# A change to a kernel

A Trainium2 kernel in raw Bass. Each change is traced through the code before it is run; then its result is given, and at the end why.

## The inputs

From the reference program:

~~~python
D_MODEL = 1024
BATCH = 1
SEQ = 512
DEPTH = 2
N_MIXERS = 2
N_POOL_LAYERS = (DEPTH + 1) // 2
N_SGU_LAYERS = DEPTH // 2
POOL_WINDOWS = (2, 4, 8, 16)
POOL_GROUPS = 4
POOL_WIDTH = D_MODEL
POOL_GROUP_DIM = POOL_WIDTH // POOL_GROUPS
SGU_CHUNK = 128
SGU_HEADS = 4
SGU_WIDTH = 2 * D_MODEL
SGU_HEAD_DIM = SGU_WIDTH // SGU_HEADS
N_EXPERTS = 64
TOP_K = 8
N_GROUPS = 8
TOPK_GROUPS = 4
EXPERT_DIM = D_MODEL // 4
SHARED_DIM = EXPERT_DIM
ROUTED_SCALE = 2.5
EXPERT_BLOCK = 128
DEEPNORM_ALPHA = (2 * DEPTH) ** 0.25
DEEPNORM_BETA = (8 * DEPTH) ** -0.25
LN_EPS = 1e-5
kernel_name = "hybrid_pool_sgu_moe_deepnorm"
_drawn_inputs = setup_inputs
def setup_inputs(seed: int = 0) -> dict:
    key = jax.random.key(seed)
    keys = iter(jax.random.split(key, 32))
    def nrm(shape, scale):
        return jax.random.normal(next(keys), shape, jnp.float32) * scale
    beta = DEEPNORM_BETA
    return {
        "x": nrm((BATCH, SEQ, D_MODEL), 1.0),
        "pool_w_in": nrm((N_POOL_LAYERS, D_MODEL, POOL_WIDTH), D_MODEL ** -0.5),
        "pool_w_grp": nrm((N_POOL_LAYERS, POOL_GROUPS, POOL_GROUP_DIM, POOL_GROUP_DIM), POOL_GROUP_DIM ** -0.5),
        "pool_scale": 1.0 + nrm((N_POOL_LAYERS, POOL_WIDTH), 0.1),
        "pool_w_out": nrm((N_POOL_LAYERS, POOL_WIDTH, D_MODEL), beta * POOL_WIDTH ** -0.5),
        "sgu_w_in": nrm((N_SGU_LAYERS, D_MODEL, 2 * SGU_WIDTH), D_MODEL ** -0.5),
        "sgu_b_in": nrm((N_SGU_LAYERS, 2 * SGU_WIDTH), 0.02),
        "sgu_ln_g": 1.0 + nrm((N_SGU_LAYERS, SGU_WIDTH), 0.1),
        "sgu_ln_b": nrm((N_SGU_LAYERS, SGU_WIDTH), 0.02),
        "sgu_w_s": nrm((N_SGU_LAYERS, SGU_HEADS, SGU_CHUNK, SGU_CHUNK), SGU_CHUNK ** -0.5),
        "sgu_b_s": 1.0 + nrm((N_SGU_LAYERS, SGU_HEADS, SGU_CHUNK), 0.1),
        "sgu_w_out": nrm((N_SGU_LAYERS, SGU_WIDTH, D_MODEL), beta * SGU_WIDTH ** -0.5),
        "ln_mix_g": 1.0 + nrm((DEPTH, D_MODEL), 0.1),
        "ln_mix_b": nrm((DEPTH, D_MODEL), 0.02),
        "moe_w_router": nrm((DEPTH, D_MODEL, N_EXPERTS), D_MODEL ** -0.5),
        "moe_router_bias": nrm((DEPTH, N_EXPERTS), 0.01),
        "moe_w_gate": nrm((DEPTH, N_EXPERTS, D_MODEL, EXPERT_DIM), D_MODEL ** -0.5),
        "moe_w_up": nrm((DEPTH, N_EXPERTS, D_MODEL, EXPERT_DIM), D_MODEL ** -0.5),
        "moe_w_down": nrm((DEPTH, N_EXPERTS, EXPERT_DIM, D_MODEL), beta * EXPERT_DIM ** -0.5),
        "moe_sh_gate": nrm((DEPTH, D_MODEL, SHARED_DIM), D_MODEL ** -0.5),
        "moe_sh_up": nrm((DEPTH, D_MODEL, SHARED_DIM), D_MODEL ** -0.5),
        "moe_sh_down": nrm((DEPTH, SHARED_DIM, D_MODEL), beta * SHARED_DIM ** -0.5),
        "ln_ffn_g": 1.0 + nrm((DEPTH, D_MODEL), 0.1),
        "ln_ffn_b": nrm((DEPTH, D_MODEL), 0.02),
    }
def setup_inputs(seed=0):
    import zlib
    import numpy as np
    out = dict(_drawn_inputs(seed))
    spreads = {}
    factors = {'sgu_b_in': 3.479, 'sgu_ln_b': 4.292}
    for name, (base, spread) in spreads.items():
        noise = np.random.default_rng([zlib.crc32(name.encode()), seed]).standard_normal(out[name].shape)
        drawn = base * np.exp(spread * noise) if base else spread * noise
        out[name] = __import__('jax').numpy.asarray(drawn.astype(out[name].dtype))
    for name, factor in factors.items():
        out[name] = (out[name] * factor).astype(out[name].dtype)
    return out
~~~

## The kernel

This version passes the check below. Parts that the changes do not touch are left out, as marked.

~~~python
from contextlib import ExitStack
import concourse.bass as bass
from concourse import mybir
ALU = mybir.AluOpType
ACT = mybir.ActivationFunctionType
AX = mybir.AxisListType
F32 = mybir.dt.float32
U32 = mybir.dt.uint32
I32 = mybir.dt.int32
P = 128
BANK = 512
CAP = 112
RING = 12
WAYS = 4
LATE = 8192
LN_EPS = 1e-5
ROUTED_SCALE = 2.5
WINDOWS = (2, 4, 8, 16)
def count(i, r, div=1, mul=1):
    return i * (mul // div) + mul * (r // div)
def wait(eng, sem, value):
    if isinstance(value, int) and value <= 0:
        return
    eng.wait_ge(sem, value)
def hybrid_trunk(nc, x, pool_w_in, pool_w_grp, pool_scale, pool_w_out, sgu_w_in, sgu_b_in, sgu_ln_g, sgu_ln_b,
                 sgu_w_s, sgu_b_s, sgu_w_out, ln_mix_g, ln_mix_b, moe_w_router, moe_router_bias, moe_w_gate,
                 moe_w_up, moe_w_down, moe_sh_gate, moe_sh_up, moe_sh_down, ln_ffn_g, ln_ffn_b, out):
    _, S, D = x.shape
    DEPTH, E, _, F = moe_w_gate.shape
    T = S // P
    K = D // P
    J = F // P
    TOP = 8
    NG = 8
    EG = E // NG
    TOPG = 4
    SW = sgu_w_in.shape[2] // 2
    KS = SW // P
    HEADS = sgu_w_s.shape[1]
    ALPHA = (2 * DEPTH) ** 0.25
    HALF = D // 2
    PASSES = -(-S // CAP)
    assert D == 1024 and S == 512 and F == 256 and E == 64 and SW == 2048 and RING == 3 * WAYS
    UNIT = 2 * D
    MIX_UNITS = (4 + 1 + 4 + 3, 8 + 8 + 8 + 3)
    MIX_BASE = (0, MIX_UNITS[0] + 3 * E)
    MOE_BASE = (MIX_UNITS[0], MIX_BASE[1] + MIX_UNITS[1])
    x1_dram = [nc.dram_tensor(f"mixed_rows_{l}", [S, D], F32, kind="Internal").ap() for l in range(DEPTH)]
    picked_dram = [nc.dram_tensor(f"picked_rows_{l}", [S * TOP, D], F32, kind="Internal").ap() for l in range(DEPTH)]
    with ExitStack() as ctx:
        def sb(name, shape, dt=F32):
            return ctx.enter_context(nc.sbuf_tensor(name, shape, dt))
        def sem(name):
            return ctx.enter_context(nc.semaphore(name))
        ps = [ctx.enter_context(nc.psum_tensor(f"ps{i}", [P, BANK], F32)) for i in range(8)]
# ... lines 56 to 59 left out
        before = sb("before", [P, P])
# ... lines 61 to 77 left out
        WORK = 18432
        work = sb("work", [P, WORK])
        def area(at, *dims):
            n = 1
            for d in dims:
                n *= d
            assert at + n <= WORK
            v = work[:, at:at + n]
            if len(dims) == 2:
                v = v.rearrange("p (a b) -> p a b", a=dims[0])
            if len(dims) == 3:
                v = v.rearrange("p (a b c) -> p a b c", a=dims[0], b=dims[1])
            return v, at + n
        gain_shift, end = area(0, 2, D)
        ZP = 16 + S
# ... lines 93 to 105 left out
        xg, at = area(end, 2, D)
# ... lines 107 to 117 left out
        scores, r_at = area(at, T, E)
# ... lines 119 to 142 left out
        dve_step = sem("dve_step")
        act_step = sem("act_step")
        out_stored = sem("out_stored")
        o_step = sem("o_step")
        pool_step = sem("pool_step")
        z_ps, z_sb, pooled_ok, grp_ps, grp_sb = map(sem, ("z_ps", "z_sb", "pooled_ok", "grp_ps", "grp_sb"))
        bias_in = [sem("bias_in0"), sem("bias_in1")]
        v_ps, v_add, v_sb, v_var, v_std, v_ok = map(sem, ("v_ps", "v_add", "v_sb", "v_var", "v_std", "v_ok"))
        ws_in, ws_cut, ws_ps, ws_ok, wsum_ps, wsum_ok = map(sem, ("ws_in", "ws_cut", "ws_ps", "ws_ok", "wsum_ps", "wsum_ok"))
        u_ps, u_sb, sp_ps, gated_ok = map(sem, ("u_ps", "u_sb", "sp_ps", "gated_ok"))
        names = ("mix_ps mix_res "
                 "x1_stored slots_ok logit_ps score_ok chosen_ok pos_ps table_ok zeroed shg_ps sh_sil_ok sh_h_ok shy_ps base_ok "
                 "onehot_ok idx_ps idx_ok gath0 gath1 t_ps xgt_a xgt_b h_ps silu_ok h_ok y_ps ya yb scat0 scat1 "
                 "rows0 rows1 rows2 rows3 rows_used "
                 "o_w o_onehot o_idx_ps o_idx o_gath o_t o_xgt_a o_xgt_b o_h o_silu o_hok o_y o_ya o_yb o_scat o_done").split()
        L = [{n: sem(f"{n}_{l}") for n in names} for l in range(DEPTH)]
        norm_var, norm_std, norm_done = map(sem, ("norm_var", "norm_std", "norm_done"))
        x_turned, xT_a, xT_b = map(sem, ("x_turned", "xT_a", "xT_b"))
        def landed_count(n):
            return 16 * (n // RING + 1)
        def expert_unit(l, i, r, k):
            n = MOE_BASE[l] + 3 * r + k
            return n % RING, i * 4 + landed_count(n)
        def gate_up_view(place):
            return ring[:, place, :].rearrange("p (c f) -> p c f", c=K)
        def down_view(place):
            return ring[:, place, :].rearrange("p (j d) -> p j d", j=J)
        block = ctx.enter_context(nc.Block())
        @block.sync
        def _(sp):
# ... lines 173 to 208 left out
            def load_expert(l, i, r):
                e = i + r
                for k, w in enumerate((moe_w_gate, moe_w_up, moe_w_down)):
                    place, _ = expert_unit(l, 0, r, k)
                    src = w[l, bass.ds(e, 1)].rearrange("o (p c) f -> p (o c f)", p=P)
                    sp.dma_start(ring[:, place, :], src).then_inc(landed[place], 16)
            for l in range(DEPTH):
# ... lines 216 to 231 left out
                with sp.Fori(1, E // WAYS) as body:
                    i = body * WAYS
                    for r in range(WAYS):
                        sp.wait_ge(s["h_ps"], count(i, r) - WAYS + 1)
                        sp.wait_ge(s["y_ps"], count(i, r) - WAYS + 1)
                        load_expert(l, i, r)
                sp.wait_ge(s["table_ok"], 2)
                n_most = sp.value_load(most_i[0:1, 0:1], min_val=0, max_val=S)
                with sp.If(n_most > CAP):
                    sp.wait_ge(s["y_ps"], E)
                    with sp.Fori(0, E) as e:
                        n_e = sp.value_load(counts_i[0:1, bass.ds(e, 1)], min_val=0, max_val=S)
                        with sp.If(n_e > CAP):
                            for k, w in enumerate((moe_w_gate, moe_w_up, moe_w_down)):
                                src = w[l, bass.ds(e, 1)].rearrange("o (p c) f -> p (o c f)", p=P)
                                sp.dma_start(ring[:, k, :], src).then_inc(s["o_w"], 16)
                            sp.wait_ge(s["o_y"], e * (PASSES - 1) + (PASSES - 1))
                            sp.sem_inc(o_step, 1)
                        with sp.Else():
                            sp.sem_inc(s["o_w"], 48)
                            sp.nop()
# ... lines 253 to 260 left out
        def _(pool):
# ... lines 262 to 277 left out
            gp.iota(tok_id[:, :], pattern=[[P, T]], base=-LATE, channel_multiplier=1,
                    allow_small_or_imprecise_dtypes=True).then_inc(consts, 1)
            gp.iota(tok_row[:, :], pattern=[[P * TOP, T]], base=-LATE, channel_multiplier=TOP,
                    allow_small_or_imprecise_dtypes=True).then_inc(consts, 1)
            gp.iota(edge, pattern=[[0, len(WINDOWS)], [1, 16]], base=1, channel_multiplier=0,
                    allow_small_or_imprecise_dtypes=True).then_inc(consts, 1)
            last_token = pool.to_reg(S - 1)
            last_row = pool.to_reg(S * TOP - 1)
            def load_gain_shift(g, b):
                pool.dma_start(gain_shift[:, 0, :], g.partition_broadcast(P)).then_inc(gain_in, 16)
                pool.dma_start(gain_shift[:, 1, :], b.partition_broadcast(P)).then_inc(gain_in, 16)
            def gather(s, i, r):
                e = count(i, r)
                pool.wait_ge(s["idx_ok"], e * 2 + 2)
                wait(pool, s["t_ps"], e - 1)
                b = r % 2
                pool.sem_inc(pool_step, 1)
                pool.indirect_dma_start(
                    out=xg[0:CAP, b, :], out_offset=None, in_=x1_dram[l][:, :],
                    in_offset=bass.IndirectOffsetOnAxis(ap=idx[r % 4][0:CAP, 0:1], axis=0),
                    bounds_check=last_token, oob_is_err=False).then_inc((s["gath0"], s["gath1"])[b], 16)
            def scatter(s, i, r):
                e = count(i, r)
                pool.wait_ge(s["ya"], e + 1)
                pool.wait_ge(s["yb"], e + 1)
                b = r % 2
                pool.sem_inc(pool_step, 1)
                pool.indirect_dma_start(
                    out=picked_dram[l][:, :],
                    out_offset=bass.IndirectOffsetOnAxis(ap=idx[r % 4][0:CAP, 1:2], axis=0),
                    in_=y_sb[0:CAP, b, :], in_offset=None,
                    bounds_check=last_row, oob_is_err=False).then_inc((s["scat0"], s["scat1"])[b], 16)
            for l in range(DEPTH):
# ... lines 311 to 329 left out
                for t in range(T):
                    pool.wait_ge(norm_done, 2 * l * T + t + 1)
                    pool.dma_start(x1_dram[l][t * P:(t + 1) * P, :], x_tok[:, t, :]).then_inc(s["x1_stored"], 16)
                load_gain_shift(ln_ffn_g[l], ln_ffn_b[l])
                gp.memset(xg[:, :, :], 0.0).then_inc(s["zeroed"], 1)
                gp.iota(slot_no, pattern=[[1, CAP]], base=0, channel_multiplier=0,
                        allow_small_or_imprecise_dtypes=True).then_inc(s["slots_ok"], 1)
                pool.wait_ge(s["zeroed"], 1)
                pool.wait_ge(s["x1_stored"], 16 * T)
                for i in range(-3, WAYS):
                    gather(s, 0, i + 3)
# ... lines 341 to 352 left out
                with pool.If(n_most > CAP):
                    pool.wait_ge(s["scat0"], 8 * E)
                    pool.wait_ge(s["scat1"], 8 * E)
                    with pool.Fori(0, E) as e:
                        n_e = pool.value_load(counts_i[0:1, bass.ds(e, 1)], min_val=0, max_val=S)
                        with pool.If(n_e > CAP):
                            for p in range(PASSES - 1):
                                q = e * (PASSES - 1) + p
                                pool.wait_ge(s["o_idx"], q * 2 + 2)
                                pool.sem_inc(pool_step, 1)
                                pool.indirect_dma_start(
                                    out=xg[0:CAP, 0, :], out_offset=None, in_=x1_dram[l][:, :],
                                    in_offset=bass.IndirectOffsetOnAxis(ap=idx[0][0:CAP, 0:1], axis=0),
                                    bounds_check=last_token, oob_is_err=False).then_inc(s["o_gath"], 16)
                                pool.wait_ge(s["o_ya"], q + 1)
                                pool.wait_ge(s["o_yb"], q + 1)
                                pool.sem_inc(pool_step, 1)
                                pool.indirect_dma_start(
                                    out=picked_dram[l][:, :],
                                    out_offset=bass.IndirectOffsetOnAxis(ap=idx[0][0:CAP, 1:2], axis=0),
                                    in_=y_sb[0:CAP, 0, :], in_offset=None,
                                    bounds_check=last_row, oob_is_err=False).then_inc(s["o_scat"], 16)
                                pool.wait_ge(s["o_scat"], q * 16 + 16)
                        with pool.Else():
                            pool.sem_inc(s["o_gath"], 16 * (PASSES - 1))
                            pool.sem_inc(s["o_scat"], 16 * (PASSES - 1))
                        pool.nop()
                with pool.Else():
                    pool.nop()
                pool.sem_inc(s["o_done"], 1)
        @block.scalar
        def _(act):
            sc = nc.scalar
            chain = [0]
            def link(ins):
                chain[0] += 1
                ins.then_inc(act_step, 1)
                act.wait_ge(act_step, chain[0])
# ... lines 391 to 399 left out
            SMALL_ALL = 16 * (5 + DEPTH)
            def turn(q):
                for t in range(T):
                    act.wait_ge(x_turned, q * T + t + 1)
                    sc.activation(xT[:, 0:4, t * P:(t + 1) * P],
                                  ps[4 + 2 * (t % 2)][:, :].rearrange("p (c n) -> p c n", c=4), ACT.Copy).then_inc(xT_a, 1)
            def norm(q, tiles=range(T)):
                for t in tiles:
                    act.wait_ge(norm_var, q * T + t + 1)
                    if q == 0 and t == 0:
                        act.wait_ge(consts, 11)
                    sc.activation(std[:, t:t + 1], mv[:, t, 1:2], ACT.Sqrt, bias=eps[:, 0:1]).then_inc(norm_std, 1)
            def silu(s, i, r):
                e = count(i, r)
                act.wait_ge(s["h_ps"], e + 1)
                wait(act, s["h_ok"], e - 1)
                sc.activation(sil[:, r % 2, :], ps[r % 2][:, 0:J * CAP], ACT.Silu).then_inc(s["silu_ok"], 1)
            def xgt_half(s, i, r):
                e = count(i, r)
                act.wait_ge(s["t_ps"], e + 1)
                wait(act, s["h_ps"], e - 1)
                sc.activation(xgT[:, r % 2, 0:4, :], ps[4][:, 0:4 * CAP].rearrange("p (c n) -> p c n", c=4),
                              ACT.Copy).then_inc(s["xgt_a"], 1)
            def y_half(s, i, r):
                e = count(i, r)
                act.wait_ge(s["y_ps"], e + 1)
                act.wait_ge(s["idx_ok"], e * 2 + 2)
                wait(act, (s["scat0"], s["scat1"])[r % 2], count(i, r, 2, 16))
                sc.activation(y_sb[0:CAP, r % 2, 0:HALF], ps[2][0:CAP, :], ACT.Copy,
                              scale=gate_col[r % 4][0:CAP, 0:1]).then_inc(s["ya"], 1)
            for l in range(DEPTH):
# ... lines 431 to 449 left out
                else:
# ... lines 451 to 459 left out
                    for j in range(KS):
                        if j == 1:
                            for t in range(T):
                                act.wait_ge(v_var, t + 1)
                                sc.activation(std[:, t:t + 1], mv[:, t, 1:2], ACT.Sqrt, bias=eps[:, 0:1]).then_inc(v_std, 1)
                        act.wait_ge(u_ps, j + 1)
                        if j == 0:
                            act.wait_ge(ws_ps, 1)
                        sc.activation(gT[:, j, :], ps[4 + j % 2][:, :], ACT.Gelu_apprx_tanh,
                                      bias=sgu_cols[:, 0, j:j + 1]).then_inc(u_sb, 1)
                norm(2 * l)
                turn(2 * l + 1)
                act.wait_ge(s["logit_ps"], 1)
                sc.activation(scores.rearrange("p t e -> p (t e)"), ps[6][:, 0:T * E], ACT.Sigmoid).then_inc(s["score_ok"], 1)
                act.wait_ge(s["shg_ps"], 1)
                for j in range(J):
                    sc.activation(sh_sil[:, j, :], ps[j][:, :], ACT.Silu).then_inc(s["sh_sil_ok"], 1)
                for i in range(-3, WAYS):
                    if i >= -1:
# ... lines 479 to 496 left out
                with act.If(n_most > CAP):
                    with act.Fori(0, E) as e:
                        n_e = act.value_load(counts_i[0:1, bass.ds(e, 1)], min_val=0, max_val=S)
                        with act.If(n_e > CAP):
                            for p in range(PASSES - 1):
                                q = e * (PASSES - 1) + p
                                act.wait_ge(s["o_t"], q + 1)
                                sc.activation(xgT[:, 0, 0:4, :], ps[4][:, 0:4 * CAP].rearrange("p (c n) -> p c n", c=4),
                                              ACT.Copy).then_inc(s["o_xgt_a"], 1)
                                act.wait_ge(s["o_h"], q + 1)
                                sc.activation(sil[:, 0, :], ps[0][:, 0:J * CAP], ACT.Silu).then_inc(s["o_silu"], 1)
                                act.wait_ge(s["o_y"], q + 1)
                                sc.activation(y_sb[0:CAP, 0, 0:HALF], ps[2][0:CAP, :], ACT.Copy,
                                              scale=gate_col[0][0:CAP, 0:1]).then_inc(s["o_ya"], 1)
                        with act.Else():
                            act.sem_inc(s["o_xgt_a"], PASSES - 1)
                            act.sem_inc(s["o_silu"], PASSES - 1)
                            act.sem_inc(s["o_ya"], PASSES - 1)
# ... lines 515 to 518 left out
                act.wait_ge(s["scat1"], 8 * E)
                act.wait_ge(s["o_done"], 1)
                picks = picked_dram[l].rearrange("(t p k) d -> t k p d", t=T, k=TOP)
                for n in range(T * TOP):
# ... lines 523 to 530 left out
        def _(dve):
            ve = nc.vector
            chain = [0]
            def link(ins):
                chain[0] += 1
                ins.then_inc(dve_step, 1)
                dve.wait_ge(dve_step, chain[0])
            def turn(q):
                for t in range(T):
                    dve.wait_ge(x_turned, q * T + t + 1)
                    ve.tensor_copy(xT[:, 4:8, t * P:(t + 1) * P],
                                   ps[5 + 2 * (t % 2)][:, :].rearrange("p (c n) -> p c n", c=4)).then_inc(xT_b, 1)
            def norm_stats(q, t):
                for h in range(2):
                    link(ve.bn_stats(stats[:, t, h, :], x_tok[:, t, h * HALF:(h + 1) * HALF]))
                ve.bn_aggr(mv[:, t, :], stats[:, t, 0:2, :].rearrange("p a b -> p (a b)")).then_inc(norm_var, 1)
            def norm_apply(q, t):
                dve.wait_ge(norm_std, q * T + t + 1)
                link(ve.reciprocal(rstd[:, t:t + 1], std[:, t:t + 1]))
                xt = x_tok[:, t, :]
                link(ve.tensor_scalar(xt, xt, mv[:, t, 0:1], rstd[:, t:t + 1], ALU.subtract, ALU.mult))
                if t == 0:
                    dve.wait_ge(gain_in, 32 * (q + 1))
                link(ve.tensor_tensor(xt, xt, gain_shift[:, 0, :], ALU.mult))
                ve.tensor_tensor(xt, xt, gain_shift[:, 1, :], ALU.add).then_inc(norm_done, 1)
            def onehot_of(s, i, r):
                e = count(i, r)
                wait(dve, s["idx_ps"], e - 1)
                ve.tensor_tensor(onehot[:, r % 2, :, :], slot_no.unsqueeze(1).to_broadcast([P, T, CAP]),
                                 posm[:, :, bass.ds(e, 1)].to_broadcast([P, T, CAP]), ALU.is_equal).then_inc(s["onehot_ok"], 1)
            def indices(s, i, r):
                e = count(i, r)
                dve.wait_ge(s["idx_ps"], e + 1)
                wait(dve, (s["scat0"], s["scat1"])[r % 2], count(i, r, 2, 16) - 16)
                wait(dve, s["ya"], e - 3)
                wait(dve, s["yb"], e - 3)
                ve.tensor_scalar(idx[r % 4][0:CAP, :], ps[6][0:CAP, 0:2], float(LATE), None, ALU.add).then_inc(s["idx_ok"], 1)
                ve.tensor_copy(gate_col[r % 4][0:CAP, :], ps[6][0:CAP, 2:3]).then_inc(s["idx_ok"], 1)
            def product(s, i, r):
                e = count(i, r)
                dve.wait_ge(s["silu_ok"], e + 1)
                wait(dve, s["y_ps"], e - 1)
                ve.tensor_tensor(hT[:, r % 2, :, :].rearrange("p j n -> p (j n)"), sil[:, r % 2, :],
                                 ps[r % 2][:, J * CAP:2 * J * CAP], ALU.mult).then_inc(s["h_ok"], 1)
            def xgt_half(s, i, r):
                e = count(i, r)
                dve.wait_ge(s["t_ps"], e + 1)
                wait(dve, s["h_ps"], e - 1)
                ve.tensor_copy(xgT[:, r % 2, 4:8, :],
                               ps[5][:, 0:4 * CAP].rearrange("p (c n) -> p c n", c=4)).then_inc(s["xgt_b"], 1)
            def y_half(s, i, r):
                e = count(i, r)
                dve.wait_ge(s["y_ps"], e + 1)
                wait(dve, (s["scat0"], s["scat1"])[r % 2], count(i, r, 2, 16))
                ve.tensor_scalar(y_sb[0:CAP, r % 2, HALF:D], ps[3][0:CAP, :], gate_col[r % 4][0:CAP, 0:1], None,
                                 ALU.mult).then_inc(s["yb"], 1)
            def route(l):
                s = L[l]
                dve.wait_ge(s["score_ok"], 1)
                link(ve.tensor_tensor(biased, scores, rb[:, l, :].unsqueeze(1).to_broadcast([P, T, E]), ALU.add))
                for t in range(T):
                    for g in range(NG):
                        m = ve.max(top2[:, t * NG + g, :], biased[:, t, g * EG:(g + 1) * EG])
                link(m)
                link(ve.tensor_tensor(gscore.rearrange("p t g -> p (t g)"), top2[:, :, 0], top2[:, :, 1], ALU.add))
                other = gscore.unsqueeze(2).to_broadcast([P, T, NG, NG])
                own = gscore.unsqueeze(3).to_broadcast([P, T, NG, NG])
                ve.tensor_tensor(g_gt, other, own, ALU.is_gt)
                link(ve.tensor_tensor(g_eq, other, own, ALU.is_equal))
                link(ve.tensor_tensor(g_eq, g_eq, lower[:, :, :].unsqueeze(1).to_broadcast([P, T, NG, NG]), ALU.mult))
                link(ve.tensor_tensor(g_gt, g_gt, g_eq, ALU.add))
                link(ve.tensor_reduce(g_rank, g_gt, axis=AX.X, op=ALU.add))
                link(ve.tensor_scalar(g_sel, g_rank, TOPG - 0.5, None, ALU.is_lt))
                link(ve.tensor_scalar(g_pen, g_sel, -1.0, 1e30, ALU.add, ALU.mult))
                by_group = masked.rearrange("p t (g k) -> p t g k", g=NG)
                link(ve.tensor_tensor(by_group, biased.rearrange("p t (g k) -> p t g k", g=NG),
                                      g_sel.unsqueeze(3).to_broadcast([P, T, NG, EG]), ALU.mult))
                link(ve.tensor_tensor(by_group, by_group, g_pen.unsqueeze(3).to_broadcast([P, T, NG, EG]), ALU.add))
                for t in range(T):
                    m = ve.max(top8[:, t, :], masked[:, t, :])
                link(m)
                for t in range(T):
                    m = ve.match_replace(taken[:, t, :], top8[:, t, :], masked[:, t, :], -3e38)
                link(m)
                link(ve.tensor_tensor(chosen, taken, masked, ALU.not_equal))
                link(ve.tensor_tensor(scores, scores, chosen, ALU.mult))
                link(ve.tensor_reduce(gsum, scores, axis=AX.X, op=ALU.add))
                link(ve.reciprocal(grec, gsum))
                link(ve.tensor_scalar(grec, grec, ROUTED_SCALE, None, ALU.mult))
                columns = table.rearrange("p t (e k) -> p t e k", k=3)
                link(ve.tensor_tensor(columns[:, :, :, 2], scores, grec.unsqueeze(2).to_broadcast([P, T, E]), ALU.mult))
                m = ve.tensor_copy(columns[:, :, :, 0], tok_id[:, :].unsqueeze(2).to_broadcast([P, T, E]))
                m.then_inc(s["chosen_ok"], 1)
                src, step = chosen, 1
                spare = [cum_a, cum_b]
                while step < E:
                    dst = spare[0]
                    ve.tensor_copy(dst[:, :, 0:step], src[:, :, 0:step])
                    link(ve.tensor_tensor(dst[:, :, step:], src[:, :, step:], src[:, :, 0:E - step], ALU.add))
                    src, step = dst, 2 * step
                    spare.reverse()
                dst = spare[0]
                link(ve.tensor_tensor(dst, src, chosen, ALU.subtract))
                link(ve.tensor_tensor(columns[:, :, :, 1], dst, tok_row[:, :].unsqueeze(2).to_broadcast([P, T, E]), ALU.add))
            def place_tokens(l):
                s = L[l]
                dve.wait_ge(s["pos_ps"], 1)
                flat = posm.rearrange("p t e -> p (t e)")
                link(ve.scalar_tensor_tensor(out=flat, in0=ps[6][:, 0:T * E], scalar=1.0,
                                             in1=chosen.rearrange("p t e -> p (t e)"), op0=ALU.add, op1=ALU.mult))
                link(ve.tensor_scalar(flat, flat, -1.0, None, ALU.add))
                link(ve.reduce_max(most, ps[6][:, T * E:(T + 1) * E], axis=AX.X))
                ve.tensor_copy(most_i[:, :], most).then_inc(s["table_ok"], 1)
                ve.tensor_copy(counts_i[:, :], ps[6][:, T * E:(T + 1) * E]).then_inc(s["table_ok"], 1)
            dve.wait_ge(consts, 11)
            link(ve.reciprocal(edge, edge))
# ... lines 647 to 649 left out
            for l in range(DEPTH):
# ... lines 651 to 713 left out
                for j in range(J):
                    dve.wait_ge(s["shg_ps"], 2)
                    dve.wait_ge(s["sh_sil_ok"], j + 1)
                    ve.tensor_tensor(sh_hT[:, j, :], sh_sil[:, j, :], ps[2 + j][:, :], ALU.mult).then_inc(s["sh_h_ok"], 1)
                place_tokens(l)
                dve.wait_ge(s["slots_ok"], 1)
                dve.wait_ge(s["x1_stored"], 16 * T)
                for t in range(T):
                    for h in range(2):
                        dve.wait_ge(s["shy_ps"], 2 * t + h + 1)
                        xt = x_tok[:, t, h * HALF:(h + 1) * HALF]
                        m = ve.scalar_tensor_tensor(out=xt, in0=xt, scalar=ALPHA, in1=ps[2 * (t % 2) + h][:, :],
                                                    op0=ALU.mult, op1=ALU.add)
                        m.then_inc(s["base_ok"], 1)
                for i in range(-3, WAYS):
                    onehot_of(s, 0, i + 3)
# ... lines 730 to 754 left out
                with dve.If(n_most > CAP):
# ... lines 756 to 758 left out
                    with dve.Fori(0, E) as e:
                        n_e = dve.value_load(counts_i[0:1, bass.ds(e, 1)], min_val=0, max_val=S)
                        with dve.If(n_e > CAP):
                            for p in range(PASSES - 1):
# ... lines 763 to 769 left out
                                ve.tensor_scalar(idx[0][0:CAP, :], ps[6][0:CAP, 0:2], float(LATE), None,
                                                 ALU.add).then_inc(s["o_idx"], 1)
                                ve.tensor_copy(gate_col[0][0:CAP, :], ps[6][0:CAP, 2:3]).then_inc(s["o_idx"], 1)
                                dve.wait_ge(s["o_t"], q + 1)
                                ve.tensor_copy(xgT[:, 0, 4:8, :],
                                               ps[5][:, 0:4 * CAP].rearrange("p (c n) -> p c n", c=4)).then_inc(s["o_xgt_b"], 1)
                                dve.wait_ge(s["o_silu"], q + 1)
                                ve.tensor_tensor(hT[:, 0, :, :].rearrange("p j n -> p (j n)"), sil[:, 0, :],
                                                 ps[0][:, J * CAP:2 * J * CAP], ALU.mult).then_inc(s["o_hok"], 1)
                                dve.wait_ge(s["o_y"], q + 1)
                                dve.wait_ge(s["o_idx"], q * 2 + 2)
                                ve.tensor_scalar(y_sb[0:CAP, 0, HALF:D], ps[3][0:CAP, :], gate_col[0][0:CAP, 0:1],
                                                 None, ALU.mult).then_inc(s["o_yb"], 1)
                                dve.wait_ge(s["o_scat"], q * 16 + 16)
                                dve.sem_inc(o_step, 1)
                        with dve.Else():
                            dve.sem_inc(s["o_onehot"], PASSES - 1)
                            dve.sem_inc(s["o_idx"], 2 * (PASSES - 1))
                            dve.sem_inc(s["o_xgt_b"], PASSES - 1)
                            dve.sem_inc(s["o_hok"], PASSES - 1)
                            dve.sem_inc(s["o_yb"], PASSES - 1)
                        dve.nop()
                with dve.Else():
                    dve.nop()
                dve.wait_ge(s["base_ok"], 2 * T)
                for t in range(T):
                    for k in range(TOP):
# ... lines 797 to 803 left out
        def _(pe):
            te = nc.tensor
            def turn(q):
                for t in range(T):
                    if q > 0:
                        pe.wait_ge(norm_done, (q - 1) * T + t + 1)
                    if t >= 2:
                        pe.wait_ge(xT_a, q * T + t - 1)
                        pe.wait_ge(xT_b, q * T + t - 1)
                    for c in range(K):
                        m = te.transpose(ps[4 + 2 * (t % 2) + c // 4][:, (c % 4) * P:(c % 4 + 1) * P],
                                         x_tok[:, t, bass.ds(c, P, step=K)], ident[:, :])
                    m.then_inc(x_turned, 1)
                pe.wait_ge(xT_a, q * T + T)
                pe.wait_ge(xT_b, q * T + T)
            def mixer_unit(l, m):
                n = MIX_BASE[l] + m
                pe.wait_ge(landed[n % RING], landed_count(n))
                return n % RING
            def token_list(s, i, r):
                e = count(i, r)
                pe.wait_ge(s["onehot_ok"], e + 1)
                wait(pe, s["idx_ok"], e * 2)
                for t in range(T):
                    m = te.matmul(ps[6][0:CAP, 0:3], onehot[:, r % 2, t, :], table[:, t, bass.ds(e * 3, 3)],
                                  start=(t == 0), stop=(t == T - 1))
                m.then_inc(s["idx_ps"], 1)
            def turn_rows(s, i, r):
                e = count(i, r)
                pe.wait_ge((s["gath0"], s["gath1"])[r % 2], count(i, r, 2, 16) + 16)
                wait(pe, s["xgt_a"], e)
                wait(pe, s["xgt_b"], e)
                for c in range(K):
                    m = te.transpose(ps[4 + c // 4][:, (c % 4) * CAP:(c % 4 + 1) * CAP],
                                     xg[0:CAP, r % 2, bass.ds(c, P, step=K)], ident[0:CAP, 0:CAP])
                m.then_inc(s["t_ps"], 1)
# ... lines 840 to 868 left out
            for l in range(DEPTH):
# ... lines 870 to 902 left out
                else:
# ... lines 904 to 920 left out
                    def spatial(j):
                        h = j * HEADS // KS
                        if j == 0:
                            pe.wait_ge(v_ok, T)
                            pe.wait_ge(wsum_ok, 1)
                        if j >= 2:
                            pe.wait_ge(gated_ok, j - 1)
                        for t in range(T):
                            m = te.matmul(ps[6 + j % 2][:, t * P:(t + 1) * P], v_tok[:, t, j * P:(j + 1) * P],
                                          wsT[:, h, :], start=True, stop=True)
                        m.then_inc(sp_ps, 1)
                    LAG = 4
# ... lines 933 to 962 left out
                    for c in range(K):
                        m = te.matmul(ps[6][:, t * E:(t + 1) * E], xT[:, c, t * P:(t + 1) * P], wr[:, l, c, :],
                                      start=(c == 0), stop=(c == K - 1))
                m.then_inc(s["logit_ps"], 1)
                pe.wait_ge(s["mix_res"], 2 * T)
                for k in range(2):
                    w = gate_up_view(mixer_unit(l, first + n_out + k))
                    for j in range(J):
                        for c in range(K):
                            m = te.matmul(ps[2 * k + j][:, :], w[:, c, bass.ds(j, P, step=J)], xT[:, c, :],
                                          start=(c == 0), stop=(c == K - 1))
                    m.then_inc(s["shg_ps"], 1)
                pe.wait_ge(s["score_ok"], 1)
                pe.wait_ge(s["chosen_ok"], 1)
                for t in range(T):
                    for b in range(t + 1):
                        te.matmul(ps[6][:, t * E:(t + 1) * E], before[:, :] if b == t else ones[:, :], chosen[:, b, :],
                                  start=(b == 0), stop=(b == t))
                for b in range(T):
                    m = te.matmul(ps[6][:, T * E:(T + 1) * E], ones[:, :], chosen[:, b, :], start=(b == 0), stop=(b == T - 1))
                m.then_inc(s["pos_ps"], 1)
                w = down_view(mixer_unit(l, first + n_out + 2))
                pe.wait_ge(s["sh_h_ok"], J)
                for t in range(T):
                    for h in range(2):
                        n = 2 * t + h
                        if n >= 4:
                            pe.wait_ge(s["base_ok"], n - 3)
                        for j in range(J):
                            m = te.matmul(ps[2 * (t % 2) + h][:, :], sh_hT[:, j, t * P:(t + 1) * P],
                                          w[:, j, h * HALF:(h + 1) * HALF], start=(j == 0), stop=(j == J - 1))
                        m.then_inc(s["shy_ps"], 1)
                pe.wait_ge(s["table_ok"], 2)
                pe.wait_ge(s["base_ok"], 2 * T)
# ... lines 997 to 1020 left out
                with pe.If(n_most > CAP):
                    with pe.Fori(0, E) as e:
                        n_e = pe.value_load(counts_i[0:1, bass.ds(e, 1)], min_val=0, max_val=S)
                        with pe.If(n_e > CAP):
                            pe.wait_ge(s["o_w"], e * 48 + 48)
                            for p in range(PASSES - 1):
                                q = e * (PASSES - 1) + p
                                pe.wait_ge(s["o_onehot"], q + 1)
                                for t in range(T):
                                    m = te.matmul(ps[6][0:CAP, 0:3], onehot[:, 0, t, :], table[:, t, bass.ds(e * 3, 3)],
                                                  start=(t == 0), stop=(t == T - 1))
                                m.then_inc(s["o_idx_ps"], 1)
                                pe.wait_ge(s["o_gath"], q * 16 + 16)
                                for c in range(K):
                                    m = te.transpose(ps[4 + c // 4][:, (c % 4) * CAP:(c % 4 + 1) * CAP],
                                                     xg[0:CAP, 0, bass.ds(c, P, step=K)], ident[0:CAP, 0:CAP])
                                m.then_inc(s["o_t"], 1)
                                pe.wait_ge(s["o_xgt_a"], q + 1)
                                pe.wait_ge(s["o_xgt_b"], q + 1)
                                for k in range(2):
                                    w = gate_up_view(k)
# ... lines 1042 to 1057 left out
                            pe.sem_inc(s["o_idx_ps"], PASSES - 1)
                            pe.sem_inc(s["o_t"], PASSES - 1)
                            pe.sem_inc(s["o_h"], PASSES - 1)
                            pe.sem_inc(s["o_y"], PASSES - 1)
# ... lines 1062 to 1064 left out
_INS = ["x", "pool_w_in", "pool_w_grp", "pool_scale", "pool_w_out", "sgu_w_in", "sgu_b_in", "sgu_ln_g", "sgu_ln_b",
        "sgu_w_s", "sgu_b_s", "sgu_w_out", "ln_mix_g", "ln_mix_b", "moe_w_router", "moe_router_bias", "moe_w_gate",
        "moe_w_up", "moe_w_down", "moe_sh_gate", "moe_sh_up", "moe_sh_down", "ln_ffn_g", "ln_ffn_b"]
def kernel(**inputs):
# ... lines 1069 to 1074 left out
    for name in _INS:
        a = _np.ascontiguousarray(inputs[name])
        arrays[f"in_{name}_dram"] = a
        args.append(nc.dram_tensor(f"in_{name}_dram", a.shape, _mybir.dt.from_np(a.dtype), kind="ExternalInput").ap())
    args.append(nc.dram_tensor("out_0_dram", tuple(inputs["x"].shape), _mybir.dt.float32, kind="ExternalOutput").ap())
# ... lines 1080 to 1083 left out
~~~

## The check

Each version is built for the chip and then run in the instruction-level simulator with its race detector on. The run must end, and the outputs must be finite and agree with the reference within bounds. A version can fail by a data race, a semaphore race, a deadlock, NaN or inf, wrong values, a read of memory that it has not written, or a refusal by the build. The simulator fills memory that was never written with NaN and refuses most reads of bytes that still belong to an earlier tile.

## Change 1, to the kernel above

~~~diff
--- before.py
+++ after.py
@@ -9,7 +9,7 @@
 I32 = mybir.dt.int32
 P = 128
 BANK = 512
-CAP = 112
+CAP = 80
 RING = 12
 WAYS = 4
 LATE = 8192
@@ -143,19 +143,20 @@
         dve_step = sem("dve_step")
         act_step = sem("act_step")
         out_stored = sem("out_stored")
-        o_step = sem("o_step")
-        pool_step = sem("pool_step")
+        carrier = sem("carrier")
         z_ps, z_sb, pooled_ok, grp_ps, grp_sb = map(sem, ("z_ps", "z_sb", "pooled_ok", "grp_ps", "grp_sb"))
         bias_in = [sem("bias_in0"), sem("bias_in1")]
         v_ps, v_add, v_sb, v_var, v_std, v_ok = map(sem, ("v_ps", "v_add", "v_sb", "v_var", "v_std", "v_ok"))
         ws_in, ws_cut, ws_ps, ws_ok, wsum_ps, wsum_ok = map(sem, ("ws_in", "ws_cut", "ws_ps", "ws_ok", "wsum_ps", "wsum_ok"))
         u_ps, u_sb, sp_ps, gated_ok = map(sem, ("u_ps", "u_sb", "sp_ps", "gated_ok"))
         names = ("mix_ps mix_res "
-                 "x1_stored slots_ok logit_ps score_ok chosen_ok pos_ps table_ok zeroed shg_ps sh_sil_ok sh_h_ok shy_ps base_ok "
+                 "x1_stored table_ok shg_ps sh_sil_ok sh_h_ok shy_ps base_ok "
                  "onehot_ok idx_ps idx_ok gath0 gath1 t_ps xgt_a xgt_b h_ps silu_ok h_ok y_ps ya yb scat0 scat1 "
                  "rows0 rows1 rows2 rows3 rows_used "
-                 "o_w o_onehot o_idx_ps o_idx o_gath o_t o_xgt_a o_xgt_b o_h o_silu o_hok o_y o_ya o_yb o_scat o_done").split()
+                 "o_w o_onehot o_idx_ps o_idx o_gath o_gathered o_t o_xgt_a o_xgt_b o_h o_silu o_hok o_y o_ya o_yb o_scat o_scattered o_done").split()
         L = [{n: sem(f"{n}_{l}") for n in names} for l in range(DEPTH)]
+        logit_ps, score_ok, chosen_ok, pos_ps, slots_ok, zeroed = map(
+            sem, ("logit_ps", "score_ok", "chosen_ok", "pos_ps", "slots_ok", "zeroed"))
         norm_var, norm_std, norm_done = map(sem, ("norm_var", "norm_std", "norm_done"))
         x_turned, xT_a, xT_b = map(sem, ("x_turned", "xT_a", "xT_b"))
         def landed_count(n):
@@ -246,7 +247,7 @@
                                 src = w[l, bass.ds(e, 1)].rearrange("o (p c) f -> p (o c f)", p=P)
                                 sp.dma_start(ring[:, k, :], src).then_inc(s["o_w"], 16)
                             sp.wait_ge(s["o_y"], e * (PASSES - 1) + (PASSES - 1))
-                            sp.sem_inc(o_step, 1)
+                            sp.sem_inc(carrier, 1)
                         with sp.Else():
                             sp.sem_inc(s["o_w"], 48)
                             sp.nop()
@@ -281,6 +282,7 @@
                     allow_small_or_imprecise_dtypes=True).then_inc(consts, 1)
             gp.iota(edge, pattern=[[0, len(WINDOWS)], [1, 16]], base=1, channel_multiplier=0,
                     allow_small_or_imprecise_dtypes=True).then_inc(consts, 1)
+            passed = pool.alloc_register("passed")
             last_token = pool.to_reg(S - 1)
             last_row = pool.to_reg(S * TOP - 1)
             def load_gain_shift(g, b):
@@ -291,7 +293,7 @@
                 pool.wait_ge(s["idx_ok"], e * 2 + 2)
                 wait(pool, s["t_ps"], e - 1)
                 b = r % 2
-                pool.sem_inc(pool_step, 1)
+                pool.sem_inc(carrier, 1)
                 pool.indirect_dma_start(
                     out=xg[0:CAP, b, :], out_offset=None, in_=x1_dram[l][:, :],
                     in_offset=bass.IndirectOffsetOnAxis(ap=idx[r % 4][0:CAP, 0:1], axis=0),
@@ -301,7 +303,7 @@
                 pool.wait_ge(s["ya"], e + 1)
                 pool.wait_ge(s["yb"], e + 1)
                 b = r % 2
-                pool.sem_inc(pool_step, 1)
+                pool.sem_inc(carrier, 1)
                 pool.indirect_dma_start(
                     out=picked_dram[l][:, :],
                     out_offset=bass.IndirectOffsetOnAxis(ap=idx[r % 4][0:CAP, 1:2], axis=0),
@@ -331,10 +333,10 @@
                     pool.wait_ge(norm_done, 2 * l * T + t + 1)
                     pool.dma_start(x1_dram[l][t * P:(t + 1) * P, :], x_tok[:, t, :]).then_inc(s["x1_stored"], 16)
                 load_gain_shift(ln_ffn_g[l], ln_ffn_b[l])
-                gp.memset(xg[:, :, :], 0.0).then_inc(s["zeroed"], 1)
+                gp.memset(xg[:, :, :], 0.0).then_inc(zeroed, 1)
                 gp.iota(slot_no, pattern=[[1, CAP]], base=0, channel_multiplier=0,
-                        allow_small_or_imprecise_dtypes=True).then_inc(s["slots_ok"], 1)
-                pool.wait_ge(s["zeroed"], 1)
+                        allow_small_or_imprecise_dtypes=True).then_inc(slots_ok, 1)
+                pool.wait_ge(zeroed, l + 1)
                 pool.wait_ge(s["x1_stored"], 16 * T)
                 for i in range(-3, WAYS):
                     gather(s, 0, i + 3)
@@ -353,29 +355,34 @@
                 with pool.If(n_most > CAP):
                     pool.wait_ge(s["scat0"], 8 * E)
                     pool.wait_ge(s["scat1"], 8 * E)
+                    pool.reg_mov(passed, 0)
                     with pool.Fori(0, E) as e:
                         n_e = pool.value_load(counts_i[0:1, bass.ds(e, 1)], min_val=0, max_val=S)
                         with pool.If(n_e > CAP):
                             for p in range(PASSES - 1):
                                 q = e * (PASSES - 1) + p
                                 pool.wait_ge(s["o_idx"], q * 2 + 2)
-                                pool.sem_inc(pool_step, 1)
+                                pool.sem_inc(carrier, 1)
                                 pool.indirect_dma_start(
                                     out=xg[0:CAP, 0, :], out_offset=None, in_=x1_dram[l][:, :],
                                     in_offset=bass.IndirectOffsetOnAxis(ap=idx[0][0:CAP, 0:1], axis=0),
                                     bounds_check=last_token, oob_is_err=False).then_inc(s["o_gath"], 16)
+                                pool.reg_add(passed, passed, 16)
+                                pool.wait_ge(s["o_gath"], pool.snap(passed))
+                                pool.sem_inc(s["o_gathered"], 1)
                                 pool.wait_ge(s["o_ya"], q + 1)
                                 pool.wait_ge(s["o_yb"], q + 1)
-                                pool.sem_inc(pool_step, 1)
+                                pool.sem_inc(carrier, 1)
                                 pool.indirect_dma_start(
                                     out=picked_dram[l][:, :],
                                     out_offset=bass.IndirectOffsetOnAxis(ap=idx[0][0:CAP, 1:2], axis=0),
                                     in_=y_sb[0:CAP, 0, :], in_offset=None,
                                     bounds_check=last_row, oob_is_err=False).then_inc(s["o_scat"], 16)
-                                pool.wait_ge(s["o_scat"], q * 16 + 16)
+                                pool.wait_ge(s["o_scat"], pool.snap(passed))
+                                pool.sem_inc(s["o_scattered"], 1)
                         with pool.Else():
-                            pool.sem_inc(s["o_gath"], 16 * (PASSES - 1))
-                            pool.sem_inc(s["o_scat"], 16 * (PASSES - 1))
+                            pool.sem_inc(s["o_gathered"], PASSES - 1)
+                            pool.sem_inc(s["o_scattered"], PASSES - 1)
                         pool.nop()
                 with pool.Else():
                     pool.nop()
@@ -469,8 +476,8 @@
                                       bias=sgu_cols[:, 0, j:j + 1]).then_inc(u_sb, 1)
                 norm(2 * l)
                 turn(2 * l + 1)
-                act.wait_ge(s["logit_ps"], 1)
-                sc.activation(scores.rearrange("p t e -> p (t e)"), ps[6][:, 0:T * E], ACT.Sigmoid).then_inc(s["score_ok"], 1)
+                act.wait_ge(logit_ps, l + 1)
+                sc.activation(scores.rearrange("p t e -> p (t e)"), ps[6][:, 0:T * E], ACT.Sigmoid).then_inc(score_ok, 1)
                 act.wait_ge(s["shg_ps"], 1)
                 for j in range(J):
                     sc.activation(sh_sil[:, j, :], ps[j][:, :], ACT.Silu).then_inc(s["sh_sil_ok"], 1)
@@ -508,6 +515,8 @@
                                 act.wait_ge(s["o_y"], q + 1)
                                 sc.activation(y_sb[0:CAP, 0, 0:HALF], ps[2][0:CAP, :], ACT.Copy,
                                               scale=gate_col[0][0:CAP, 0:1]).then_inc(s["o_ya"], 1)
+                                act.wait_ge(s["o_ya"], q + 1)
+                                act.sem_inc(carrier, 1)
                         with act.Else():
                             act.sem_inc(s["o_xgt_a"], PASSES - 1)
                             act.sem_inc(s["o_silu"], PASSES - 1)
@@ -586,7 +595,7 @@
                                  ALU.mult).then_inc(s["yb"], 1)
             def route(l):
                 s = L[l]
-                dve.wait_ge(s["score_ok"], 1)
+                dve.wait_ge(score_ok, l + 1)
                 link(ve.tensor_tensor(biased, scores, rb[:, l, :].unsqueeze(1).to_broadcast([P, T, E]), ALU.add))
                 for t in range(T):
                     for g in range(NG):
@@ -620,7 +629,7 @@
                 columns = table.rearrange("p t (e k) -> p t e k", k=3)
                 link(ve.tensor_tensor(columns[:, :, :, 2], scores, grec.unsqueeze(2).to_broadcast([P, T, E]), ALU.mult))
                 m = ve.tensor_copy(columns[:, :, :, 0], tok_id[:, :].unsqueeze(2).to_broadcast([P, T, E]))
-                m.then_inc(s["chosen_ok"], 1)
+                m.then_inc(chosen_ok, 1)
                 src, step = chosen, 1
                 spare = [cum_a, cum_b]
                 while step < E:
@@ -634,7 +643,7 @@
                 link(ve.tensor_tensor(columns[:, :, :, 1], dst, tok_row[:, :].unsqueeze(2).to_broadcast([P, T, E]), ALU.add))
             def place_tokens(l):
                 s = L[l]
-                dve.wait_ge(s["pos_ps"], 1)
+                dve.wait_ge(pos_ps, l + 1)
                 flat = posm.rearrange("p t e -> p (t e)")
                 link(ve.scalar_tensor_tensor(out=flat, in0=ps[6][:, 0:T * E], scalar=1.0,
                                              in1=chosen.rearrange("p t e -> p (t e)"), op0=ALU.add, op1=ALU.mult))
@@ -716,7 +725,7 @@
                     dve.wait_ge(s["sh_sil_ok"], j + 1)
                     ve.tensor_tensor(sh_hT[:, j, :], sh_sil[:, j, :], ps[2 + j][:, :], ALU.mult).then_inc(s["sh_h_ok"], 1)
                 place_tokens(l)
-                dve.wait_ge(s["slots_ok"], 1)
+                dve.wait_ge(slots_ok, l + 1)
                 dve.wait_ge(s["x1_stored"], 16 * T)
                 for t in range(T):
                     for h in range(2):
@@ -780,8 +789,8 @@
                                 dve.wait_ge(s["o_idx"], q * 2 + 2)
                                 ve.tensor_scalar(y_sb[0:CAP, 0, HALF:D], ps[3][0:CAP, :], gate_col[0][0:CAP, 0:1],
                                                  None, ALU.mult).then_inc(s["o_yb"], 1)
-                                dve.wait_ge(s["o_scat"], q * 16 + 16)
-                                dve.sem_inc(o_step, 1)
+                                dve.wait_ge(s["o_scattered"], q + 1)
+                                dve.sem_inc(carrier, 1)
                         with dve.Else():
                             dve.sem_inc(s["o_onehot"], PASSES - 1)
                             dve.sem_inc(s["o_idx"], 2 * (PASSES - 1))
@@ -963,7 +972,7 @@
                     for c in range(K):
                         m = te.matmul(ps[6][:, t * E:(t + 1) * E], xT[:, c, t * P:(t + 1) * P], wr[:, l, c, :],
                                       start=(c == 0), stop=(c == K - 1))
-                m.then_inc(s["logit_ps"], 1)
+                m.then_inc(logit_ps, 1)
                 pe.wait_ge(s["mix_res"], 2 * T)
                 for k in range(2):
                     w = gate_up_view(mixer_unit(l, first + n_out + k))
@@ -972,15 +981,15 @@
                             m = te.matmul(ps[2 * k + j][:, :], w[:, c, bass.ds(j, P, step=J)], xT[:, c, :],
                                           start=(c == 0), stop=(c == K - 1))
                     m.then_inc(s["shg_ps"], 1)
-                pe.wait_ge(s["score_ok"], 1)
-                pe.wait_ge(s["chosen_ok"], 1)
+                pe.wait_ge(score_ok, l + 1)
+                pe.wait_ge(chosen_ok, l + 1)
                 for t in range(T):
                     for b in range(t + 1):
                         te.matmul(ps[6][:, t * E:(t + 1) * E], before[:, :] if b == t else ones[:, :], chosen[:, b, :],
                                   start=(b == 0), stop=(b == t))
                 for b in range(T):
                     m = te.matmul(ps[6][:, T * E:(T + 1) * E], ones[:, :], chosen[:, b, :], start=(b == 0), stop=(b == T - 1))
-                m.then_inc(s["pos_ps"], 1)
+                m.then_inc(pos_ps, 1)
                 w = down_view(mixer_unit(l, first + n_out + 2))
                 pe.wait_ge(s["sh_h_ok"], J)
                 for t in range(T):
@@ -1030,7 +1039,7 @@
                                     m = te.matmul(ps[6][0:CAP, 0:3], onehot[:, 0, t, :], table[:, t, bass.ds(e * 3, 3)],
                                                   start=(t == 0), stop=(t == T - 1))
                                 m.then_inc(s["o_idx_ps"], 1)
-                                pe.wait_ge(s["o_gath"], q * 16 + 16)
+                                pe.wait_ge(s["o_gathered"], q + 1)
                                 for c in range(K):
                                     m = te.transpose(ps[4 + c // 4][:, (c % 4) * CAP:(c % 4 + 1) * CAP],
                                                      xg[0:CAP, 0, bass.ds(c, P, step=K)], ident[0:CAP, 0:CAP])
~~~

### Trace

1. Hunks, in diff order.
 - `CAP` goes from 112 to 80. It sizes the xg rows, idx and gate rows, onehot columns, y_sb rows and PSUM column slices, and sets `PASSES`.
 - `o_step` and `pool_step` merge into `carrier`. Six per-layer semaphores (logit_ps, score_ok, chosen_ok, pos_ps, slots_ok, zeroed) become global; o_gathered and o_scattered join the per-layer list.
 - sp: the overflow tail increments `carrier`.
 - pool: register `passed`; gather and scatter increment `carrier`; zeroed and slots_ok are global, with waits at l+1.
 - pool overflow: `reg_mov`, `reg_add`, snapped waits on o_gath and o_scat, new increments of o_gathered and o_scattered, and an Else that raises those two.
 - act: logit_ps and score_ok global; a wait on o_ya plus a `carrier` increment ends each overflow pass.
 - dve: score_ok, chosen_ok, pos_ps, slots_ok global; the overflow tail waits on o_scattered.
 - pe: global names; the overflow transposes wait on o_gathered.

2. Semaphore total. One of two step semaphores goes (-1), twelve per-layer instances become six (-6), and two new names over two layers add four. The net is -3, so the 256 limit in the Trainium skill's overview moves no nearer.

3. Shapes under CAP = 80. The transposes write `(c % 4) * CAP`, ending at column 320 of 512. `ps[r % 2][:, J * CAP:2 * J * CAP]` is columns 160 to 320. Token lists write 80 partitions, with `start=(t == 0)` for each group. Operands start at partition 0. Every SBUF buffer sized by CAP shrinks, so the `area` assertions get easier. Nothing here exceeds a bank.

4. Is the overflow branch now taken? The mean load is 512*8/64 = 64 tokens per expert. A binomial spread is about 7.5, so some of 64 experts very probably exceed 80, while 112 was far out. `PASSES` = ceil(512/80) = 7, so six overflow passes cover slots 80 to 559, at least the possible 512. The branch must therefore be correct. The onehot offset of each pass lies in the left-out lines 763 to 769.

5. Pool counts, with e = 0..2 not overflowing and e = 3 overflowing. Three Else trips raise o_gathered and o_scattered to 18 each; `passed` stays 0. At e = 3, p = 0: q = 18, o_idx must reach 38, which is 36 from dve's Else plus two. The gather raises o_gath to 16; `passed` is 16; the wait is 16. Then o_gathered is 19 and pe waits for q+1 = 19. The scatter raises o_scat to 16 and the same `passed` serves. At p = 5, `passed` is 96, q = 23, and o_gathered and o_scattered reach 24. A later overflowing expert starts from 96 on both DMA semaphores. Layer 1 has its own o_gath and o_scat, and `pool.reg_mov(passed, 0)` runs again. The register is read through `snap` after each add, as the language requires. The counts agree.

6. Does pe see the rows of the gather? Pool's increment of o_gathered follows its own wait for the full DMA count. The DMA page says the full 16 means all data landed, and only one gather is outstanding on o_gath. Order carries through pool's in-order wait and increment.

7. Reuse across passes. idx[0] and y_sb[.., 0, ..] may be rewritten only after the scatter, and gate_col[0] only after both y halves. Dve waits `o_scattered >= q + 1` before leaving the pass, and pool increments it only after o_scat is full. Act's next y write waits on o_y, which follows pe's wait on o_onehot from dve's next pass. xg slot 0 is overwritten after o_idx of the next pass, whose indices come through pe after its earlier transposes. All three are ordered.

8. Could an Else increment satisfy a wait early? On act, the last activation raises o_ya on completion, while a following Else does `act.sem_inc(s["o_ya"], PASSES - 1)` from the sequencer. The PSUM page warns that a sequencer increment may fire before an earlier engine instruction completes. Example: e = 3 ends at q = 23, so pool waits for o_ya at 24; an Else adding 6 to 23 would give 29 too soon. The new `act.wait_ge(s["o_ya"], q + 1)`, carried by the `carrier` increment, holds act until 24. For o_xgt_a and o_silu, act's own later waits on o_h and o_y imply completion.

9. The same question elsewhere. Dve's o_yb is complete before o_scattered, which it awaits; its o_idx has an explicit wait. Pool awaits both DMAs. On pe, o_t is closed by the wait on o_xgt_a. For o_h and o_y, the tail of pe's pass is in lines 1042 to 1057, left out; whether pe waits on o_y before a following Else cannot be decided there. This stays the main uncertainty, for `sp.wait_ge(s["o_y"], ...)`, act and dve would all be exposed.

10. o_w still mixes DMA increments and `sp.sem_inc(s["o_w"], 48)`. At e = 3 it stands at 144, three loads make 192, and pe waits for 192, only the full total. Sp then waits for o_y = 24 before going on, so no Else overlaps loads in flight. The DMA page's advice that a DMA semaphore be 0 at first use is not kept here: its first load can find 144. The same page describes completion as plain increments, with HWDGE posting the rest from the sequencer, so the sum is right, though the advice leaves some risk.

11. Deadlock check with e = 4 not overflowing. Every semaphore on which a later overflowing expert waits rises by its Else amount: o_onehot 6, o_idx 12, o_gathered 6, o_scattered 6, o_xgt_a, o_xgt_b, o_silu, o_ya, o_hok and o_yb 6; pe adds 6 to o_idx_ps, o_t, o_h and o_y, and sp 48 to o_w. No absolute wait on the raw o_gath or o_scat remains in the printed lines, so dropping their Else increments is consistent.

12. Global semaphores. In layer 0 the waits are for 1, in layer 1 for 2, with one increment each per layer: the last logit matmul, the sigmoid, the tok_id copy, the last count matmul, the slot iota, the memset. Layer 1's slot iota follows pool's waits on norm_done from layer 1, which dve raises after layer 0's slots_ok wait. The pe, act and dve chains for logits, scores and positions likewise cross the whole MoE of layer 0 first. No increment can stand in for another.

13. `carrier` is raised by four engines and waited on by none, so no wait can be met by the wrong increment.

14. Empty slots. A zero index becomes 8192, above 511 and 4095, so gather and scatter skip it. Its xg row holds memset zeros or an earlier token's row, both finite, and pool awaits `zeroed` at l+1 before gathering.

15. Weighing. No printed line yields a certain failure. The riskiest new access is pe's transpose of xg[0:80, 0, :] in an overflow pass, closed by `pool.wait_ge(s["o_gath"], pool.snap(passed))` before `pool.sem_inc(s["o_gathered"], 1)`. What remains is a possible semaphore race on o_y in left-out lines, and o_w's mixed increments. The forecast is a pass, with a semaphore race the likeliest alternative.

Verdict before the run: it passes the check (chance of passing: 66 in 100).

### Result

The version passed the check.

## Why change 1 passed

A near version failed with a semaphore race:

~~~text
SemaphoreRace: Activation (I-1439) increments semaphore 187:o_ya_0 from 354 to 360 and is not ordered after PE (I-5531)'s wait for it >= 354, which can be met by Activation (I-1435) (incremented it to 354) and also by this update: on hardware the wait may pass after either.
~~~

From that version to this one:

~~~diff
--- before.py
+++ after.py
@@ -516,4 +516,6 @@
                                 sc.activation(y_sb[0:CAP, 0, 0:HALF], ps[2][0:CAP, :], ACT.Copy,
                                               scale=gate_col[0][0:CAP, 0:1]).then_inc(s["o_ya"], 1)
+                                act.wait_ge(s["o_ya"], q + 1)
+                                act.sem_inc(carrier, 1)
                         with act.Else():
                             act.sem_inc(s["o_xgt_a"], PASSES - 1)
~~~

The overflow branch mixes two kinds of increment on one semaphore. An overflowing expert raises `o_ya` from its last activation, on completion; a following non-overflowing expert raises it by `PASSES - 1` = 6 with a bare `act.sem_inc`. The PSUM page gives the rule: engine-attached updates fire on completion, while a sequencer instruction does not wait for earlier engine work to complete.

The near version lacks `act.wait_ge(s["o_ya"], q + 1)` and `act.sem_inc(carrier, 1)`. Its message fits: 354 = 59 × 6, the count after e = 58, p = 5 (q = 353), and I-1439 raises 354 to 360, which is the Else at e = 59. I-1435 is likely the y activation of that last pass. If the 6 lands early, 353 becomes 359 and a wait for 354 passes before the y half is written. The waiter named is PE; its line is among the left-out ones. Pool's `pool.wait_ge(s["o_ya"], q + 1)`, which precedes the scatter, has the same exposure.

In this version act holds at 354 until the activation completes, so only that activation can first meet the wait. Likely the `carrier` increment gives the wait an instruction to sit on. The simulator passed this version; the chip was not run.

The trace in hindsight. The forecast was right. Step 8 decided it: it takes the last activation's increment against the Else increment and closes it with the added act wait; its example (23 + 6 = 29 against a wait for 24) is the message's case at a smaller expert. It names pool as the waiter; the message names PE.

Step 9 left pe's tail open because its lines are left out. The message shows PE waiting for `o_ya` at 354; act raises that only after `o_y`, so `o_h` and `o_y` are likely complete before a following pe Else, and the pass agrees. Step 4's estimate of overflow is borne out by the 354. Step 10's mixed increments on `o_w` passed the simulator; its start at 144 is the step's own example, which the run does not show, and the chip was not run. Steps 4, 7 and 9 rested partly on left-out lines.

To carry over. When a semaphore is raised by an engine instruction in one branch and by a bare `sem_inc` in the other, check that the bare increment is ordered after the engine's own last completion, for instance by a wait on it, or after every wait that the bare increment could help to meet.
